# A change to a kernel

A Trainium2 kernel in Tile. Each change is traced through the code before it is run; then its result is given, and at the end why.

## The inputs

From the reference program:

~~~python
D_MODEL = 1024
BATCH = 1
SEQ = 1024
DEPTH = 1
D_MIX = D_MODEL
POOL_WINDOWS = (2, 4, 8, 16)
POOL_GROUPS = len(POOL_WINDOWS)
POOL_CH = 64
POOL_WIDTH = POOL_GROUPS * POOL_CH
MAX_WIN = max(POOL_WINDOWS)
HGRN_WIDTH = D_MIX - POOL_WIDTH
HGRN_HEAD_DIM = 128
HGRN_HEADS = HGRN_WIDTH // HGRN_HEAD_DIM
CHUNK = 64
D_FF = 4 * D_MODEL
RMS_EPS = 1e-5
IN_WIDTH = POOL_WIDTH + 4 * HGRN_WIDTH
kernel_name = "hymba_pool_hgrn2_hybrid"
_drawn_inputs = setup_inputs
def setup_inputs(seed: int = 0) -> dict:
    key = jax.random.key(seed)
    ks = jax.random.split(key, 12)
    f32 = jnp.float32
    x = jax.random.normal(ks[0], (BATCH, SEQ, D_MODEL), f32)
    norm_mix_g = 1.0 + 0.05 * jax.random.normal(ks[1], (DEPTH, D_MODEL), f32)
    w_in = jax.random.normal(ks[2], (DEPTH, D_MODEL, IN_WIDTH), f32) * D_MODEL ** -0.5
    pool_w = jax.random.normal(ks[3], (DEPTH, POOL_GROUPS, POOL_CH, POOL_CH), f32) * POOL_CH ** -0.5
    pool_scale = 1.0 + 0.1 * jax.random.normal(ks[4], (DEPTH, POOL_WIDTH), f32)
    hgrn_lb_logits = 0.5 * jax.random.normal(ks[5], (DEPTH, HGRN_WIDTH), f32)
    hgrn_norm_g = 1.0 + 0.05 * jax.random.normal(ks[6], (DEPTH, HGRN_WIDTH), f32)
    w_out = jax.random.normal(ks[7], (DEPTH, D_MIX, D_MODEL), f32) * D_MIX ** -0.5
    norm_mlp_g = 1.0 + 0.05 * jax.random.normal(ks[8], (DEPTH, D_MODEL), f32)
    w_up = jax.random.normal(ks[9], (DEPTH, D_MODEL, D_FF), f32) * D_MODEL ** -0.5
    w_down = jax.random.normal(ks[10], (DEPTH, D_FF, D_MODEL), f32) * D_FF ** -0.5
    final_norm_g = 1.0 + 0.05 * jax.random.normal(ks[11], (D_MODEL,), f32)
    return {"x": x, "norm_mix_g": norm_mix_g, "w_in": w_in, "pool_w": pool_w,
            "pool_scale": pool_scale, "hgrn_lb_logits": hgrn_lb_logits,
            "hgrn_norm_g": hgrn_norm_g, "w_out": w_out, "norm_mlp_g": norm_mlp_g,
            "w_up": w_up, "w_down": w_down, "final_norm_g": final_norm_g}
def setup_inputs(seed=0):
    import zlib
    import numpy as np
    out = dict(_drawn_inputs(seed))
    spreads = {}
    factors = {}
    for name, (base, spread) in spreads.items():
        noise = np.random.default_rng([zlib.crc32(name.encode()), seed]).standard_normal(out[name].shape)
        drawn = base * np.exp(spread * noise) if base else spread * noise
        out[name] = __import__('jax').numpy.asarray(drawn.astype(out[name].dtype))
    for name, factor in factors.items():
        out[name] = (out[name] * factor).astype(out[name].dtype)
    return out
~~~

## The kernel

This version passes the check below.

~~~python
from contextlib import ExitStack
import numpy as np
import concourse.bass as bass
import concourse.tile as tile
from concourse import mybir
from concourse.masks import make_identity
from concourse._compat import with_exitstack
F32 = mybir.dt.float32
F32R = mybir.dt.float32r
BF16 = mybir.dt.bfloat16
U8 = mybir.dt.uint8
AF = mybir.ActivationFunctionType
ALU = mybir.AluOpType
P = 128
S = 1024
D = 1024
NT = S // P
KT = D // P
POOL_W = 256
HW = 768
NH = 6
D_FF = 4096
EPS = 1e-5
WINDOWS = (2, 4, 8, 16)
PAD = 16
MIXED_AT = 3
LAGS = {"start": 9, "near": (3, 0), "level": 4, "64": 2, "keys": 3, "updates": 2, "output": 4}
WARM_UP = 14
MIX_ORDER = (2, 3, 4, 5, 6, 0, 1, 7)
LEVELS = (1, 2, 4, 8, 16, 32)
FF_GROUP = 4
N_GROUPS = D_FF // (P * FF_GROUP)
def storage_tile(chunk):
    return chunk // 2 + chunk % 2 * (NT // 2)
def storage_rows():
    order = np.empty((NT, P), np.int64)
    for c in range(NT):
        chunk = np.arange(c * P, (c + 1) * P)
        order[storage_tile(c)] = chunk[::-1] if c % 2 else chunk
    return order.reshape(S)
@with_exitstack
def kernel_body(
    ctx: ExitStack,
    tc: tile.TileContext,
    x: bass.AP,
    x_t: bass.AP,
    norm_mix_g: bass.AP,
    w_in: bass.AP,
    pool_w: bass.AP,
    pool_scale: bass.AP,
    hgrn_lb_logits: bass.AP,
    hgrn_norm_g: bass.AP,
    w_out: bass.AP,
    norm_mlp_g: bass.AP,
    w_up: bass.AP,
    w_down: bass.AP,
    final_norm_g: bass.AP,
    masks_in: bass.AP,
    pool_const: bass.AP,
    out: bass.AP,
):
    nc = tc.nc
    pe, act, dve, pool = nc.tensor, nc.scalar, nc.vector, nc.gpsimd
    const = ctx.enter_context(tc.tile_pool(name="const", bufs=1))
    big = ctx.enter_context(tc.tile_pool(name="big", bufs=4))
    psd = ctx.enter_context(tc.tile_pool(name="psd", bufs=3, space=bass.MemoryType.PSUM))
    pss = ctx.enter_context(tc.tile_pool(name="pss", bufs=2, space=bass.MemoryType.PSUM))
    psm = ctx.enter_context(tc.tile_pool(name="psm", bufs=3, space=bass.MemoryType.PSUM))
    def dense_ps(name):
        return psd.tile([P, 512], F32, tag="dense", name=name)
    def score_ps(name):
        return pss.tile([P, 512], F32, tag="score", name=name)
    def misc_ps(name):
        return psm.tile([P, 512], F32, tag="misc", name=name)
    ident = const.tile([P, P], F32, name="ident")
    make_identity(nc, ident)
    dmask = const.tile([P, 32], U8, name="dmask")
    lmask = const.tile([P, len(LEVELS) * 2, NT // 2, 32], U8, name="lmask")
    ones = const.tile([P, 32], F32, name="ones")
    pconst = const.tile([P, 2, PAD + 1], F32, name="pconst")
    nhalf = const.tile([P, NT], F32, name="nhalf")
    pool.memset(nhalf, -0.5)
    junk = const.tile([P, 512], BF16, name="junk")
    g1 = const.tile([P, KT], F32, name="g1")
    pscale = const.tile([P, 2], F32, name="pscale")
    hg = const.tile([P, NH], F32, name="hg")
    lbl = const.tile([P, NH], F32, name="lbl")
    lb = const.tile([P, NH], F32, name="lb")
    om = const.tile([P, NH], F32, name="om")
    pw = const.tile([P, 2, P], F32, name="pw")
    def bcast_row(row, name):
        t = const.tile([P, D], F32, tag="gb", name=name)
        nc.sync.dma_start(t, row.partition_broadcast(P))
        return t
    def split(hi, lo, src):
        act.copy(hi, src)
        dve.tensor_tensor(out=lo, in0=src, in1=hi.bitcast(F32), op=ALU.subtract)
    def mm3(ps, lhs, rhs, start, stop):
        (lh, ll), (rh, rl) = lhs, rhs
        pe.matmul(ps, lh, rh, start=start, stop=False)
        pe.matmul(ps, lh, rl, start=False, stop=False)
        pe.matmul(ps, ll, rh, start=False, stop=stop)
    def rstd_of(ss, n, width, small, name):
        ms = small.tile([P, n], F32, tag="ms", name=f"ms_{name}")
        dve.tensor_scalar(ms, ss, 1.0 / width, EPS, op0=ALU.mult, op1=ALU.add)
        r = small.tile([P, n], F32, tag="rstd", name=f"rstd_{name}")
        pool.tensor_tensor(out=r, in0=ms, in1=nhalf[:, :n], op=ALU.pow)
        return r
    def transposed(src, hi, lo, col, name):
        for b in range(2):
            pt = misc_ps(f"pt_{name}_{b}")
            for j in range(4):
                pe.transpose(pt[:, j * P:(j + 1) * P], src[:, (4 * b + j) * P:(4 * b + j + 1) * P], ident)
            pv = pt.rearrange("p (j t) -> p j t", j=4)
            split(hi[:, 4 * b:4 * b + 4, col:col + P], lo[:, 4 * b:4 * b + 4, col:col + P], pv)
    def big_pair(name):
        return [
            tuple(big.tile([P, KT, 512], F32R, tag="big", name=f"{name}_{part}{h}") for part in ("hi", "lo"))
            for h in range(2)
        ]
    small = ctx.enter_context(tc.tile_pool(name="small", bufs=4))
    wring = {"raw": [], "split": [], "n": 0}
    wring["raw"] += [ctx.enter_context(tc.tile_pool(name="wraw", bufs=2))] * 2
    wring["split"] += [ctx.enter_context(tc.tile_pool(name="wsplit", bufs=4))] * 4
    def load_w(src, shape, name, queue=nc.sync):
        n = wring["n"]
        wring["n"] += 1
        raw = wring["raw"][n % len(wring["raw"])].tile([P, *shape], F32, tag="raw", name=f"raw_{name}")
        queue.dma_start(raw, src)
        pool_ = wring["split"][n % len(wring["split"])]
        hi = pool_.tile([P, *shape], F32R, tag="whi", name=f"whi_{name}")
        lo = pool_.tile([P, *shape], F32R, tag="wlo", name=f"wlo_{name}")
        split(hi, lo, raw)
        return hi, lo
    w_in_v = w_in[0].rearrange("(j p) c -> p j c", p=P)
    w_up_v = w_up[0].rearrange("(j p) c -> p j c", p=P)
    mixp = tc.alloc_tile_pool(name="mixp", bufs=NH, side="right")
    mix = [None] * KT
    with ExitStack() as pa:
        ha = pa.enter_context(tc.tile_pool(name="ha", bufs=2))
        HALF = S // 2
        V0 = POOL_W + 2 * HW
        def strided(t, offset, dims):
            ap = t[:, :] if len(t.shape) == 2 else t.rearrange("p a b -> p (a b)")
            return bass.AP(ap.tensor, ap.offset + offset, [ap.ap[0], *[list(d) for d in dims]])
        def queries(t, m):
            return strided(t, m, [(HALF - m, 2), (2 * m, HALF // (2 * m)), (1, m)])
        def keys(t, m):
            return strided(t, 0, [(HALF + m, 2), (2 * m, HALF // (2 * m)), (1, m)])
        def sibling(t, of_keys, m):
            n = HALF // m
            off, step = (1, n - 1) if of_keys else (0, n + 1)
            return strided(t, off, [(step, 2), (2, n // 2), (0, m)])
        def v_weights(pair):
            c0 = V0 + pair * 256
            return [load_w(w_in_v[:, 4 * b:4 * b + 4, c0:c0 + 256], [4, 256], f"v{pair}_{b}") for b in range(2)]
        warm = small.tile([P, 1], F32, tag="ss", name="warm")
        act.activation(warm, nhalf[:, :1], AF.Square)
        act.dma_start(g1, norm_mix_g)
        dve.memset(junk, 0.0)
        for i in range(WARM_UP):
            pe.matmul(score_ps(f"warm_{i}"), junk[:, :P], junk, start=True, stop=True)
        x_t_v = x_t.rearrange("(j p) t -> p j t", p=P)
        def load_xt(h, b, tag, bufs=2):
            t = ha.tile([P, 2, HALF], F32, tag=tag, name=f"xt_{h}_{b}", bufs=bufs)
            nc.sync.dma_start(t, x_t_v[:, 2 * b:2 * b + 2, h * HALF:(h + 1) * HALF])
            return t
        def load_rows(i):
            t = ha.tile([P, D], F32, tag=("T", "Kn")[i % 2], name=f"xn_{i}", bufs=1)
            nc.sync.dma_start(t, x[0, i * P:(i + 1) * P, :])
            return t
        scores = ha.tile([P, NT, P], F32, name="scores", tag="scores", bufs=1)
        hT = big_pair("hT")
        vts = {}
        pool.memset(pw, 0.0)
        pool.memset(scores, 0.0)
        rms_col = const.tile([P, NT], F32, name="rms_col")
        rms_row = const.tile([P, S], F32, tag="gb", name="rms_row")
        def split_xt(t, h, b):
            for e in range(2):
                j = 2 * b + e
                hi, lo = hT[h][0][:, j, :], hT[h][1][:, j, :]
                act.activation(hi, t[:, e, :], AF.Copy, scale=g1[:, j:j + 1])
                dve.scalar_tensor_tensor(
                    out=lo, in0=t[:, e, :], scalar=g1[:, j:j + 1], in1=hi.bitcast(F32), op0=ALU.mult, op1=ALU.subtract
                )
        def row_scales(h, tiles):
            ss = small.tile([P, 4], F32, tag="sso", name=f"ssx_{h}")
            for i, t in enumerate(tiles):
                squares = ha.tile([P, D], BF16, tag="pair", name=f"squares_{h}_{i}", bufs=3)
                act.activation(squares, t, AF.Square, accum_out=ss[:, i:i + 1])
            ms = small.tile([P, 4], F32, tag="ms", name=f"msx_{h}")
            dve.tensor_scalar(ms, ss, 1.0 / D, EPS, op0=ALU.mult, op1=ALU.add)
            r = rms_col[:, 4 * h:4 * h + 4]
            pool.tensor_tensor(out=r, in0=ms, in1=nhalf[:, :4], op=ALU.pow)
            rb = ha.tile([P, 4, P], F32, tag="pair", name=f"rb_{h}", bufs=3)
            dve.tensor_copy(rb, r[:, :, None].to_broadcast([P, 4, P]))
            pt = misc_ps(f"pt_rms_{h}")
            for i in range(4):
                pe.transpose(pt[:, i * P:(i + 1) * P], rb[:, i, :], ident)
            act.copy(rms_row[:, h * HALF:(h + 1) * HALF], pt)
        def finish(work):
            while True:
                try:
                    next(work)
                except StopIteration as end:
                    return end.value
        def dense_V(pair, ws, i):
            if i == 0:
                for hd in (2 * pair, 2 * pair + 1):
                    vts[hd] = ha.tile([P, NT, P], F32, tag="V", name=f"V_{hd}", bufs=3)
            ps = dense_ps(f"ps_v{pair}_{i}")
            for e in range(2):
                h, c = hT[(i + e) // 4], ((i + e) % 4) * P
                for j in range(KT):
                    w = ws[j // 4]
                    mm3(
                        ps[:, e * 256:(e + 1) * 256],
                        (h[0][:, j, c:c + P], h[1][:, j, c:c + P]),
                        (w[0][:, j % 4, :], w[1][:, j % 4, :]),
                        j == 0, j == KT - 1,
                    )
                    if j % 2:
                        yield
            return ps
        def scaled_V(pair, ps, i):
            for hd in range(2):
                for e in range(2):
                    act.activation(
                        vts[2 * pair + hd][:, i + e, :], ps[:, e * 256 + hd * P:e * 256 + (hd + 1) * P],
                        AF.Copy, scale=rms_col[:, i + e:i + e + 1],
                    )
        def col_tile(c0, name):
            return load_w(w_in_v[:, :, c0:c0 + P], [KT, P], name)
        def dense_T(dst, w, h, name):
            ps = dense_ps(f"ps_{name}_{h}")
            for j in range(KT):
                mm3(ps, (w[0][:, j, :], w[1][:, j, :]), (hT[h][0][:, j, :], hT[h][1][:, j, :]), j == 0, j == KT - 1)
                yield
            rv, pv = rms_row[:, h * HALF:(h + 1) * HALF], ps
            if len(dst.shape) == 3:
                rv, pv = rv.rearrange("p (c t) -> p c t", t=P), pv.rearrange("p (c t) -> p c t", t=P)
            dve.tensor_tensor(out=dst, in0=pv, in1=rv, op=ALU.mult)
            return ps
        def gated(t, w, h, name):
            sl = t[:, h * HALF:(h + 1) * HALF]
            ps = yield from dense_T(sl, w, h, name)
            act.activation(ps, sl, AF.Sigmoid)
            dve.tensor_tensor(out=sl, in0=ps, in1=sl, op=ALU.mult)
        def forget(f, k, w, h, hd):
            f, k = (t[:, h * HALF:(h + 1) * HALF] for t in (f, k))
            yield from dense_T(k, w, h, f"f{hd}")
            act.activation(f, k, AF.Sigmoid)
            act.activation(k, k, AF.Sigmoid, scale=-1.0)
            dve.tensor_scalar(k, k, om[:, hd:hd + 1], None, op0=ALU.mult)
            pool.tensor_scalar(f, f, om[:, hd:hd + 1], lb[:, hd:hd + 1], op0=ALU.mult, op1=ALU.add)
        def head_tiles(hd):
            return [ha.tile([P, S], F32, tag=tag, name=f"{tag}_{hd}") for tag in "QFK"]
        def gate_input(hd):
            return ha.tile([P, S], F32, tag="G", name=f"g_{hd}", bufs=1)
        def q_weights(hd):
            return col_tile(POOL_W + hd * P, f"q_{hd}")
        def f_weights(hd):
            return col_tile(POOL_W + HW + hd * P, f"f{hd}")
        xts, xns, w0 = {}, [], []
        for b, tag in enumerate("QQKK"):
            xts[0, b] = load_xt(0, b, tag)
            split_xt(xts[0, b], 0, b)
            if b < 2:
                c0 = V0
                w0.append(load_w(w_in_v[:, 4 * b:4 * b + 4, c0:c0 + 256], [4, 256], f"v0_{b}"))
        xns = [load_rows(i) for i in range(4)]
        wq = q_weights(0)
        for b, tag in enumerate("FFGS"):
            xts[1, b] = load_xt(1, b, tag, 2 if tag == "F" else 1)
            if b == 1:
                wf = f_weights(0)
            split_xt(xts[1, b], 1, b)
        xns += [load_rows(i) for i in range(4, NT)]
        pool.memset(ones, 1.0)
        mraw = ha.tile([P, len(LEVELS) * 2 + 1, 32], mybir.dt.int32, tag="Kn", name="mraw", bufs=1)
        nc.sync.dma_start(mraw, masks_in)
        nc.sync.dma_start(pconst, pool_const)
        nc.sync.dma_start(pscale, pool_scale)
        nc.sync.dma_start(hg, hgrn_norm_g)
        nc.sync.dma_start(lbl, hgrn_lb_logits)
        for k in range(2):
            for e in range(2):
                nc.sync.dma_start(pw[e * 64:(e + 1) * 64, k, e * 64:(e + 1) * 64], pool_w[0, 2 * k + e])
        for li in range(0, 2 * len(LEVELS), 2):
            act.copy(lmask[:, li:li + 2], mraw[:, li:li + 2, None, :].to_broadcast([P, 2, NT // 2, 32]))
        act.copy(dmask, mraw[:, 2 * len(LEVELS), :])
        mx = small.tile([P, NH], F32, tag="lbt", name="lb_shift")
        dve.tensor_tensor(out=mx, in0=lbl, in1=lbl, op=ALU.subtract)
        ex = small.tile([P, NH], F32, tag="lbt", name="lb_exp")
        act.activation(ex, mx, AF.Exp)
        rc = small.tile([P, NH], F32, tag="lbt", name="lb_rcp")
        dve.reciprocal(rc, ex)
        sm = small.tile([P, NH], F32, tag="lbt", name="lb_soft")
        dve.tensor_tensor(out=sm, in0=ex, in1=rc, op=ALU.mult)
        dve.tensor_tensor(out=lb, in0=sm, in1=sm, op=ALU.subtract)
        dve.tensor_scalar(om, lb, -1.0, 1.0, op0=ALU.mult, op1=ALU.add)
        q, f, k = head_tiles(0)
        for h in range(2):
            vps = [finish(dense_V(0, w0, i)) for i in (4 * h, 4 * h + 2)]
            row_scales(h, xns[4 * h:4 * h + 4])
            for e, ps in enumerate(vps):
                scaled_V(0, ps, 4 * h + 2 * e)
            finish(gated(q, wq, h, "q_0"))
            finish(forget(f, k, wf, h, 0))
        def column_sums(ps, terms, cols):
            for g in range(4):
                pe.matmul(ps[g * 32:(g + 1) * 32, cols], ones, terms[:, :, g, :], start=True, stop=True)
        def hgrn(hd, q, f, k, vt):
            sc = scores
            d0 = ha.tile([P, S], F32, tag="pair", name=f"d0_{hd}", bufs=3)
            dve.tensor_tensor(out=d0, in0=q, in1=k, op=ALU.mult)
            dve.tensor_tensor(out=q, in0=q, in1=f, op=ALU.mult)
            d1 = ha.tile([P, HALF], F32, tag="pair", name=f"d1_{hd}", bufs=3)
            dve.tensor_tensor(
                out=d1.rearrange("p (a n m) -> p a n m", a=2, m=1), in0=queries(q, 1), in1=keys(k, 1), op=ALU.mult
            )
            dec = ha.tile([P, S], F32, tag="T", name=f"dec_{hd}", bufs=1)
            t_m, off = deepen(q, k, f, dec, 0, 1)
            ps = score_ps(f"sc_{hd}_near")
            yield LAGS["near"][0]
            column_sums(ps, d0.rearrange("p (c g x) -> p c g x", g=4, x=32), slice(0, 256))
            yield LAGS["near"][1]
            column_sums(ps, d1.rearrange("p (c g x) -> p c g x", g=4, x=16), slice(256, 384))
            for g in range(4):
                pr = slice(g * 32, (g + 1) * 32)
                dve.copy_predicated(
                    sc[pr, :, pr], dmask[pr, None, :].to_broadcast([32, NT, 32]),
                    ps[pr, :256].rearrange("p (c x) -> p c x", x=32),
                )
                dve.copy_predicated(
                    strided(sc[pr], 1 + g * 32, [(HALF - 1, 2), (P, NT // 2), (2, 16)]),
                    lmask[pr, 0:2, :, g % 2 * 16:g % 2 * 16 + 16],
                    ps[pr, 256:384].rearrange("p (a c x) -> p a c x", a=2, x=16),
                )
            for li, m in enumerate(LEVELS[1:], 1):
                if m > 2:
                    t_m, off = deepen(q, k, t_m, dec, off, m // 2)
                kq = ha.tile([P, 2, HALF], F32, tag="pair", name=f"kq_{hd}_{m}", bufs=3)
                ks, qs = kq[:, 0, :], kq[:, 1, :].rearrange("p (a j x) -> p a j x", a=2, x=P // 2)
                act.copy(strided(ks, 0, [(m, 2), (2 * m, HALF // (2 * m)), (1, m)]), keys(k, m))
                act.copy(qs.rearrange("p a j (n m) -> p a (j n) m", m=m), queries(q, m))
                yield LAGS["level"]
                ps = score_ps(f"sc_{hd}_{m}")
                for c in range(NT // 2):
                    for g in range(2):
                        pe.matmul(
                            strided(ps[g * 64:(g + 1) * 64], c * 32, [(128, 2), (1, 32)]),
                            ks[:, c * P + g * 64:c * P + (g + 1) * 64], qs[:, :, c, g * 32:(g + 1) * 32],
                            start=True, stop=True,
                        )
                for g in range(2):
                    pr = slice(g * 64, (g + 1) * 64)
                    for a in range(2):
                        dve.copy_predicated(
                            strided(sc[pr], g * 64 + (a * HALF or m), [(P, NT // 2), (2 * m, 32 // m), (1, m)]),
                            lmask[pr, 2 * li + a, :, :].rearrange("p j (n m) -> p j n m", m=m),
                            ps[pr, a * P:(a + 1) * P].rearrange("p (j n m) -> p j n m", j=NT // 2, m=m),
                        )
            t_m, off = deepen(q, k, t_m, dec, off, 32)
            yield LAGS["64"]
            ps = score_ps(f"sc_{hd}_64")
            for i in (0, 4, 1, 5, 2, 6, 3, 7):
                a = i // 4 * 64
                pe.matmul(
                    ps[a:a + 64, i * 64:(i + 1) * 64], k[:, i * P + a:i * P + a + 64],
                    q[:, i * P + 64 - a:i * P + P - a], start=True, stop=True,
                )
            act.copy(sc[:64, :4, 64:], ps[:64, :256].rearrange("p (c t) -> p c t", c=4))
            act.copy(sc[64:, 4:, :64], ps[64:, 256:].rearrange("p (c t) -> p c t", c=4))
            t_m, off = deepen(q, k, t_m, dec, off, 64)
            kn = ha.tile([P, NT, P], F32, tag="Kn", name=f"kn_{hd}", bufs=1)
            st = ha.tile([P, NT, P], F32, tag="S", name=f"st_{hd}", bufs=1)
            yield LAGS["keys"]
            for b in range(2):
                pt = misc_ps(f"ptk_{hd}_{b}")
                for c in range(4 - b):
                    t0 = (4 * b + c) * P
                    pe.transpose(pt[:, c * P:(c + 1) * P], k[:, t0:t0 + P], ident)
                act.copy(kn[:, 4 * b:4 * b + 4 - b, :], pt[:, :(4 - b) * P].rearrange("p (c t) -> p c t", c=4 - b))
            yield LAGS["updates"]
            pus = []
            for b in range(2):
                pu = misc_ps(f"pu_{hd}_{b}")
                for c in range(4 - b):
                    i = 4 * b + c
                    pe.matmul(pu[:, c * P:(c + 1) * P], kn[:, i, :], vt[:, i, :], start=True, stop=True)
                pus.append(pu)
            for c in range(NT - 1):
                i, nxt = storage_tile(c), storage_tile(c + 1)
                u = pus[i // 4][:, (i % 4) * P:(i % 4 + 1) * P]
                if c == 0:
                    dve.tensor_copy(st[:, nxt, :], u)
                else:
                    dve.scalar_tensor_tensor(
                        out=st[:, nxt, :], in0=st[:, i, :], scalar=t_m[:, i:i + 1], in1=u, op0=ALU.mult, op1=ALU.add,
                    )
            yield LAGS["output"]
            on = ha.tile([P, NT, P], F32, tag="Kn", name=f"on_{hd}", bufs=1)
            for b in range(2):
                po = misc_ps(f"po_{hd}_{b}")
                for c in range(4):
                    i = 4 * b + c
                    pe.matmul(po[:, c * P:(c + 1) * P], sc[:, i, :], vt[:, i, :], start=True, stop=i == 0)
                    if i:
                        pe.matmul(po[:, c * P:(c + 1) * P], q[:, i * P:(i + 1) * P], st[:, i, :], start=False, stop=True)
                ss = small.tile([P, 4], F32, tag="sso", name=f"sso_{hd}_{b}")
                for c in range(4):
                    act.activation(junk[:, :P], po[:, c * P:(c + 1) * P], AF.Square, accum_out=ss[:, c:c + 1])
                r = rstd_of(ss, 4, P, small, f"o_{hd}_{b}")
                dve.tensor_tensor(
                    out=on[:, 4 * b:4 * b + 4, :], in0=po.rearrange("p (c t) -> p c t", c=4),
                    in1=r[:, :, None].to_broadcast([P, 4, P]), op=ALU.mult,
                )
            return on
        def deepen(q, k, t_m, dec, off, m):
            n = S // (2 * m)
            dve.tensor_tensor(out=queries(q, m), in0=queries(q, m), in1=sibling(t_m, False, m), op=ALU.mult)
            dve.tensor_tensor(out=keys(k, m), in0=keys(k, m), in1=sibling(t_m, True, m), op=ALU.mult)
            tv = t_m.rearrange("p (n two) -> p n two", two=2)
            nxt = dec[:, off:off + n]
            dve.tensor_tensor(out=nxt, in0=tv[:, :, 0], in1=tv[:, :, 1], op=ALU.mult)
            return nxt, off + n
        def mixed(hd, on, gate):
            t = mixp.tile([P, S], F32, tag="mix", name=f"mix_{2 + hd}")
            for b in range(2):
                pt = misc_ps(f"pto_{hd}_{b}")
                for c in range(4):
                    pe.transpose(pt[:, c * P:(c + 1) * P], on[:, 4 * b + c, :], ident)
                sl = slice(b * 512, (b + 1) * 512)
                dve.scalar_tensor_tensor(
                    out=t[:, sl], in0=pt, scalar=hg[:, hd:hd + 1], in1=gate[:, sl], op0=ALU.mult, op1=ALU.mult
                )
            mix[2 + hd] = t
        def by_chunk(ap, h):
            v = ap.rearrange("p (c two t) -> p c two t", two=2, t=P)[:, :, h, :]
            return v[:, :, ::-1] if h else v
        def pool_input(kt):
            u = ha.tile([P, S], F32, tag="GQ"[kt], name=f"u_{kt}", bufs=1 + kt)
            w = col_tile(kt * P, f"pool{kt}")
            for h in range(2):
                yield from dense_T(by_chunk(u, h), w, h, f"pool{kt}")
            wins = [ha.tile([P, S], F32, tag=tag, name=f"win{tag}_{kt}") for tag in "KF"]
            prev = u
            for lev in range(2 * kt + 2):
                sh = 1 << lev
                w = wins[lev % 2]
                dve.tensor_copy(w[:, :sh], prev[:, :sh])
                dve.tensor_tensor(out=w[:, sh:], in0=prev[:, sh:], in1=prev[:, :S - sh], op=ALU.add)
                prev = w
            for e in range(2):
                pr = slice(e * 64, (e + 1) * 64)
                w = wins[e]
                dve.tensor_tensor(out=w[pr, :PAD], in0=w[pr, :PAD], in1=pconst[pr, kt, :PAD], op=ALU.mult)
                dve.scalar_tensor_tensor(
                    out=u[pr, :], in0=w[pr, :], scalar=pconst[pr, kt, PAD:], in1=u[pr, :],
                    op0=ALU.mult, op1=ALU.subtract,
                )
            return u
        def pool_output(kt, u):
            t = ha.tile([P, S], F32, tag="V", name=f"mix_{kt}", bufs=3)
            for b in range(2):
                ps = misc_ps(f"psp_{kt}_{b}")
                pe.matmul(ps, pw[:, kt, :], u[:, b * 512:(b + 1) * 512], start=True, stop=True)
                for h in range(2):
                    c0 = h * 512 + b * 256
                    dve.tensor_scalar(
                        t[:, c0:c0 + 256].rearrange("p (c t) -> p c t", t=P), by_chunk(ps, h),
                        pscale[:, kt:kt + 1], None, op0=ALU.mult,
                    )
            mix[kt] = t
        def beside(hd):
            if hd + 1 < NH:
                heads[hd + 1] = q, f, k = head_tiles(hd + 1)
                wq = q_weights(hd + 1)
                for h in range(2):
                    yield from gated(q, wq, h, f"q_{hd + 1}")
                wf = f_weights(hd + 1)
                for h in range(2):
                    yield from forget(f, k, wf, h, hd + 1)
                if hd % 2 == 1:
                    pair = (hd + 1) // 2
                    vw = v_weights(pair)
                    for i in range(0, NT, 2):
                        ps = yield from dense_V(pair, vw, i)
                        scaled_V(pair, ps, i)
            else:
                u0 = yield from pool_input(0)
                u1 = yield from pool_input(1)
            gates[hd] = g = gate_input(hd)
            wg = col_tile(POOL_W + 3 * HW + hd * P, f"g_{hd}")
            for h in range(2):
                yield from gated(g, wg, h, f"g_{hd}")
                if hd + 1 == NH:
                    pool_output(h, (u0, u1)[h])
        heads, gates = {0: (q, f, k)}, {}
        with tc.manual_schedule(engines={mybir.EngineType.PE}):
            chain = hgrn(0, *heads[0], vts[0])
            lag = next(chain) + LAGS["start"]
            for hd in range(NH):
                work = beside(hd)
                step = 0
                while lag is not None:
                    for _ in range(lag):
                        next(work, None)
                    if step == MIXED_AT and hd:
                        mixed(hd - 1, on, gates[hd - 1])
                    step += 1
                    try:
                        lag = next(chain)
                    except StopIteration as end:
                        on, lag = end.value, None
                if hd + 1 < NH:
                    chain = hgrn(hd + 1, *heads[hd + 1], vts[hd + 1])
                    lag = next(chain)
                finish(work)
            mixed(NH - 1, on, gates[NH - 1])
        def row_block(src, r0, n, c0, name):
            return load_w(src[r0 * P:(r0 + n) * P, c0:c0 + 512].rearrange("(j p) c -> p j c", p=P), [n, 512], name)
        def out_weights(dh):
            blocks = [None] * (KT // 2)
            for j in MIX_ORDER[:-1:2]:
                blocks[j // 2] = row_block(w_out[0], j // 2 * 2, 2, dh * 512, f"wo_{dh}_{j // 2}")
            return blocks
        ws = out_weights(0)
        mT = big_pair("mT")
        for h in range(2):
            for j in MIX_ORDER:
                split(mT[h][0][:, j, :], mT[h][1][:, j, :], mix[j][:, h * 512:(h + 1) * 512])
    mixp.release()
    with ExitStack() as pb:
        xb = pb.enter_context(tc.tile_pool(name="xb", bufs=8, reuse_waits="tile"))
        wring["raw"].append(pb.enter_context(tc.tile_pool(name="wraw_b", bufs=1, reuse_waits="tile")))
        wring["split"] += [pb.enter_context(tc.tile_pool(name="wsplit_b", bufs=2, reuse_waits="tile"))] * 2
        hb = pb.enter_context(tc.tile_pool(name="hb", bufs=1, side="right", reuse_waits="tile"))
        xs = []
        for i in range(NT):
            t = xb.tile([P, D], F32, tag="x", name=f"x_{i}")
            nc.sync.dma_start(t, x[0, i * P:(i + 1) * P, :])
            xs.append(t)
        g2 = bcast_row(norm_mlp_g, "g2")
        sss = [small.tile([P, 2], F32, tag="ss2", name=f"ss2_{i}", bufs=8) for i in range(NT)]
        def rstd_of_parts(parts, name):
            for n, ss in enumerate(parts):
                t = small.tile([P, 1], F32, tag="part", name=f"ms{n}_{name}", bufs=8)
                if n == 0:
                    dve.tensor_scalar(t, ss, 1.0 / D, EPS, op0=ALU.mult, op1=ALU.add)
                else:
                    dve.scalar_tensor_tensor(out=t, in0=ss, scalar=1.0 / D, in1=ms, op0=ALU.mult, op1=ALU.add)
                ms = t
            r = small.tile([P, 1], F32, tag="rstd", name=f"rstd_{name}")
            pool.tensor_tensor(out=r, in0=ms, in1=nhalf[:, :1], op=ALU.pow)
            return r
        hns = []
        def mlp_input(i):
            transposed(hns[i], *h2T[i // 4], (i % 4) * P, f"h2_{i}")
        h2T = None
        for dh in range(2):
            if dh:
                ws = out_weights(dh)
            cs = slice(dh * 512, (dh + 1) * 512)
            pso = {}
            for i in range(NT):
                ahead = [i] if i > 1 else [0, 1] if i == 0 else []
                for e in ahead:
                    pso[e] = dense_ps(f"ps_o_{dh}_{e}")
                for n, j in enumerate(MIX_ORDER):
                    w = ws[j // 2]
                    for e in ahead:
                        m, c = mT[e // 4], (e % 4) * P
                        mm3(pso[e], (m[0][:, j, c:c + P], m[1][:, j, c:c + P]), (w[0][:, j % 2, :], w[1][:, j % 2, :]), n == 0, n == KT - 1)
                ps = pso[i]
                dve.tensor_tensor(out=xs[i][:, cs], in0=ps, in1=xs[i][:, cs], op=ALU.add)
                act.activation(junk, xs[i][:, cs], AF.Square, accum_out=sss[i][:, dh:dh + 1])
                if dh:
                    r = rstd_of_parts([sss[i][:, e:e + 1] for e in range(2)], f"n2_{i}")
                    hn = hb.tile([P, D], F32, tag="hid", name=f"hn_{i}", bufs=8)
                    dve.scalar_tensor_tensor(out=hn, in0=xs[i], scalar=r, in1=g2, op0=ALU.mult, op1=ALU.mult)
                    hns.append(hn)
                    if i == 4:
                        h2T = big_pair("h2T")
                    for n in {4: (0, 1), 5: (2,), 6: (3,)}.get(i, ()):
                        mlp_input(n)
        gf = bcast_row(final_norm_g[None, :], "gf")
        for g in range(N_GROUPS):
            hid = [
                tuple(hb.tile([P, S], F32R, tag="hid", name=f"hid{part}_{g}_{a}", bufs=8) for part in "hl")
                for a in range(FF_GROUP)
            ]
            wus = [load_w(w_up_v[:, :, (g * FF_GROUP + a) * P:(g * FF_GROUP + a + 1) * P], [KT, P], f"wu_{g}_{a}") for a in range(FF_GROUP)]
            order = [(a, h) for h in range(2) for a in range(FF_GROUP)] if g == 0 else [(a, h) for a in range(FF_GROUP) for h in range(2)]
            for a, h in order:
                ps = dense_ps(f"ps_u_{g}_{a}_{h}")
                w = wus[a]
                for j in range(KT):
                    mm3(ps, (w[0][:, j, :], w[1][:, j, :]), (h2T[h][0][:, j, :], h2T[h][1][:, j, :]), j == 0, j == KT - 1)
                r = hb.tile([P, 512], F32, tag="relu", name=f"relu_{g}_{a}_{h}", bufs=2)
                act.activation(r, ps, AF.Relu)
                sl = slice(h * 512, (h + 1) * 512)
                sq = hb.tile([P, 512], F32, tag="sq", name=f"sq_{g}_{a}_{h}", bufs=2)
                dve.tensor_tensor(out=sq, in0=ps, in1=r, op=ALU.mult)
                split(hid[a][0][:, sl], hid[a][1][:, sl], sq)
                if g == h == 0:
                    for n in ((4,), (5, 6), (7,), ())[a]:
                        mlp_input(n)
            wds = [
                [row_block(w_down[0], g * FF_GROUP + 2 * b, 2, dh * 512, f"wd_{g}_{dh}_{b}") for b in range(2)]
                for dh in range(2)
            ]
            last = g == N_GROUPS - 1
            pieces = [(i, c0, 512) for c0 in (0, 512) for i in range(NT)]
            if last:
                pieces = [(i, c0, n) for i in range(NT) for c0, n in ([(0, 512), (512, 512)] if i + 1 < NT else [(0, 512), (512, 256), (768, 256)])]
            for i, c0, n in pieces:
                cs = slice(c0, c0 + n)
                ps = dense_ps(f"ps_d_{g}_{c0}_{i}")[:, :n]
                c = slice(i * P, (i + 1) * P)
                for a in range(FF_GROUP):
                    w = wds[c0 // 512][a // 2]
                    wc = slice(c0 % 512, c0 % 512 + n)
                    mm3(ps, (hid[a][0][:, c], hid[a][1][:, c]), (w[0][:, a % 2, wc], w[1][:, a % 2, wc]), a == 0, a == FF_GROUP - 1)
                dve.tensor_tensor(out=xs[i][:, cs], in0=ps, in1=xs[i][:, cs], op=ALU.add)
                if not last:
                    continue
                if c0 == 0:
                    sss[i] = []
                    y = [hb.tile([P, 512], F32, tag=tag, name=f"y{tag}_{i}", bufs=2) for tag in ("relu", "sq")]
                ss = small.tile([P, 1], F32, tag="ss3", name=f"ss3_{i}_{c0}")
                act.activation(junk[:, :n], xs[i][:, cs], AF.Square, accum_out=ss)
                sss[i].append(ss)
                dve.tensor_tensor(out=y[c0 // 512][:, wc], in0=xs[i][:, cs], in1=gf[:, cs], op=ALU.mult)
                if c0 + n == D:
                    r = rstd_of_parts(sss[i], f"n3_{i}")
                    dve.tensor_scalar(y[0], y[0], r, None, op0=ALU.mult)
                    act.mul(y[1], y[1], r)
                    for oh in range(2):
                        (nc.sync, act)[oh].dma_start(out[0, i * P:(i + 1) * P, oh * 512:(oh + 1) * 512], y[oh])
_INS = [
    "x", "x_t", "norm_mix_g", "w_in", "pool_w", "pool_scale", "hgrn_lb_logits", "hgrn_norm_g",
    "w_out", "norm_mlp_g", "w_up", "w_down", "final_norm_g",
]
_BY_COLUMN = ["norm_mix_g", "pool_scale", "hgrn_lb_logits", "hgrn_norm_g"]
_OUTS = [((1, S, D), "float32")]
def _constants():
    s, col = np.arange(P)[:, None], np.arange(32)[None, :]
    masks = np.zeros((P, 2 * len(LEVELS) + 1, 32), np.int32)
    for li, m in enumerate(LEVELS):
        for odd in range(2):
            masks[:, 2 * li + odd, :] = s // m == 2 * ((s // 64 * 32 + col) // m) + odd
    masks[:, -1, :] = s % 32 == col
    pc = np.zeros((P, 2, PAD + 1), np.float32)
    for kt in range(2):
        for e in range(2):
            win = WINDOWS[2 * kt + e]
            pc[e * 64:(e + 1) * 64, kt, :PAD] = win / np.minimum(np.arange(PAD) + 1, win)
            pc[e * 64:(e + 1) * 64, kt, PAD] = 1.0 / win
    return {"masks": masks, "pool_const": pc}
def kernel(**inputs):
    import concourse.bacc as _bacc
    import concourse.tile as _tile
    from concourse import mybir as _mybir
    from concourse.bass_utils import run_bass_kernel_spmd as _run
    nc = _bacc.Bacc("TRN2", target_bir_lowering=False, num_devices=1)
    arrays, args = {}, []
    order = storage_rows()
    given = {n: np.ascontiguousarray(inputs[n]) for n in _INS if n != "x_t"}
    given["x"] = np.ascontiguousarray(given["x"][:, order])
    given["x_t"] = np.ascontiguousarray(given["x"][0].T)
    for n in _BY_COLUMN:
        given[n] = np.ascontiguousarray(given[n].reshape(-1, P).T)
    given = {n: given[n] for n in _INS}
    for name, a in {**given, **_constants()}.items():
        arrays[f"in_{name}_dram"] = a
        args.append(nc.dram_tensor(f"in_{name}_dram", a.shape, _mybir.dt.from_np(a.dtype), kind="ExternalInput").ap())
    for i, (shape, dtype) in enumerate(_OUTS):
        dt = _mybir.dt.from_np(np.dtype(dtype))
        args.append(nc.dram_tensor(f"out_{i}_dram", shape, dt, kind="ExternalOutput").ap())
    with _tile.TileContext(nc) as tc:
        kernel_body(tc, *args)
    r = _run(nc, [arrays], core_ids=[0])
    return np.ascontiguousarray(r.results[0]["out_0_dram"][:, np.argsort(order)])
~~~

## The check

Each version is built for the chip and then run in the instruction-level simulator with its race detector on. The run must end, and the outputs must be finite and agree with the reference within bounds. A version can fail by a data race, a semaphore race, a deadlock, NaN or inf, wrong values, a read of memory that it has not written, or a refusal by the build. The simulator fills memory that was never written with NaN and refuses most reads of bytes that still belong to an earlier tile. Tile gives a tile its slot at its first write; tiles of one tag take their slots in the order in which the code first writes them, while other ready work may be reordered; a deadlock over slots is found when the kernel is built.

## Change 1, to the kernel above

~~~diff
--- before.py
+++ after.py
@@ -25,7 +25,7 @@
 PAD = 16
 MIXED_AT = 3
 LAGS = {"start": 9, "near": (3, 0), "level": 4, "64": 2, "keys": 3, "updates": 2, "output": 4}
-WARM_UP = 14
+WARM_UP = 10
 MIX_ORDER = (2, 3, 4, 5, 6, 0, 1, 7)
 LEVELS = (1, 2, 4, 8, 16, 32)
 FF_GROUP = 4
@@ -163,7 +163,9 @@
         x_t_v = x_t.rearrange("(j p) t -> p j t", p=P)
         def load_xt(h, b, tag, bufs=2):
             t = ha.tile([P, 2, HALF], F32, tag=tag, name=f"xt_{h}_{b}", bufs=bufs)
-            nc.sync.dma_start(t, x_t_v[:, 2 * b:2 * b + 2, h * HALF:(h + 1) * HALF])
+            for e in range(2 if h == b == 0 else 1):
+                js = slice(e, e + 1) if h == b == 0 else slice(0, 2)
+                nc.sync.dma_start(t[:, js], x_t_v[:, 2 * b + js.start:2 * b + js.stop, h * HALF:(h + 1) * HALF])
             return t
         def load_rows(i):
             t = ha.tile([P, D], F32, tag=("T", "Kn")[i % 2], name=f"xn_{i}", bufs=1)
@@ -213,11 +215,12 @@
             for e in range(2):
                 h, c = hT[(i + e) // 4], ((i + e) % 4) * P
                 for j in range(KT):
-                    w = ws[j // 4]
+                    per = KT // len(ws)
+                    w = ws[j // per]
                     mm3(
                         ps[:, e * 256:(e + 1) * 256],
                         (h[0][:, j, c:c + P], h[1][:, j, c:c + P]),
-                        (w[0][:, j % 4, :], w[1][:, j % 4, :]),
+                        (w[0][:, j % per, :], w[1][:, j % per, :]),
                         j == 0, j == KT - 1,
                     )
                     if j % 2:
@@ -264,11 +267,9 @@
             return col_tile(POOL_W + HW + hd * P, f"f{hd}")
         xts, xns, w0 = {}, [], []
         for b, tag in enumerate("QQKK"):
+            w0.append(load_w(w_in_v[:, 2 * b:2 * b + 2, V0:V0 + 256], [2, 256], f"v0_{b}"))
             xts[0, b] = load_xt(0, b, tag)
             split_xt(xts[0, b], 0, b)
-            if b < 2:
-                c0 = V0
-                w0.append(load_w(w_in_v[:, 4 * b:4 * b + 4, c0:c0 + 256], [4, 256], f"v0_{b}"))
         xns = [load_rows(i) for i in range(4)]
         wq = q_weights(0)
         for b, tag in enumerate("FFGS"):
~~~

### Trace

Step 1. The hunks in order.
- `WARM_UP` 14 to 10: fewer matmuls from `junk` into tag "score" (pool `pss`, 2 banks).
- `load_xt`: for h = b = 0 the one load becomes two DMAs of [P, 1, 512] into `t[:, js]`; other calls keep one.
- `dense_V`: `per = KT // len(ws)` replaces the constant 4, for `ws[j // per]` and index `j % per`.
- Prologue loop: `w0` now receives one `load_w` per b, four loads of shape [2, 256], each before its `load_xt`. The two [4, 256] loads and the local `c0` go away. Tags touched: "raw" (2 slots), "whi" and "wlo" (4 slots each).

Step 2. Warm-up. `dve.memset(junk, 0.0)` still precedes `pe.matmul(score_ps(...), junk[:, :P], junk, start=True, stop=True)`. Ten score tiles alternate over two slots, nothing reads them, and each starts its own group. The later score tiles also write with `start=True`. Nothing depends on the count, so this is timing only.

Step 3. `load_xt`. For h = b = 0: e = 0 gives js = slice(0, 1), destination `t[:, 0:1]`, source `x_t_v[:, 0:1, 0:512]`. e = 1 gives slice(1, 2) and source rows 1:2. For any other pair, `range(1)` gives js = slice(0, 2) and source `2b:2b+2`. Both sides have shape [P, 1, 512] or [P, 2, 512]. Are the two DMAs ordered with the readers? `split_xt` reads `t[:, e, :]`, and Tile records each write of the tile, so each reader waits for the DMA that wrote its bytes. The two DMAs write disjoint bytes, so their order with each other is immaterial. Covered.

Step 4. `dense_V` indices. With pair 0, len(ws) = 4 and per = 2: j = 0 reads `w0[0]` index 0, j = 3 reads `w0[1]` index 1, j = 7 reads `w0[3]` index 1. The load b covers rows 2b and 2b+1, columns V0:V0+256, which matches. For later pairs `v_weights` returns 2 blocks, per = 4, and indices are as before. Values are right.

Step 5. Names. `V0` is assigned at the head of the block, before the loop. The removed `c0` was read only in the removed call; `v_weights`, `col_tile`, `pool_output`, `row_block` and the `pieces` loop bind their own. No NameError.

Step 6. Tag "raw", 2 slots. Order of first writes: v0_0, v0_1, v0_2, v0_3, q_0, f0. v0_2's DMA waits for the split of v0_0, which needs its whi and wlo slots (the first of four). v0_3 waits for v0_1's split likewise. q_0 waits for v0_2's split and f0 for v0_3's. Those four splits have free slots in "whi" and "wlo", so the raw DMAs all get through.

Step 7. Tags "whi" and "wlo", 4 slots each. `wring["split"]` holds the same pool four times, `bufs=4`, so there are exactly four slots per tag. A slot is sized to the largest tile of the tag (8·128·4 = 4096 B), and a [2, 256] tile of 2048 B still takes a whole one. Before the change the prologue wrote v0_0, v0_1, q_0, f0: four tiles, a full fit. Now it writes v0_0, v0_1, v0_2, v0_3, q_0, f0: six tiles. So q_0 is the fifth and needs one of the V tiles released. When does that happen?

Step 8. Readers of the V tiles. The driver loop is:
`for h in range(2): vps = [finish(dense_V(0, w0, i)) for i in (4 * h, 4 * h + 2)]`, then `row_scales`, `scaled_V`, `gated(q, wq, h, "q_0")`, `forget(f, k, wf, h, 0)`.
h = 0 runs dense_V for i = 0 and 2; h = 1 runs it for i = 4 and 6. Each call runs j = 0..7 and so reads all four of `w0`. The last reader of every v0_b is therefore a matmul into ps_v0_6. None of the four slots can be released before that.

Step 9. Could the scheduler issue ps_v0_4 and ps_v0_6 ahead of the q_0 work? This part lies outside `tc.manual_schedule`, so PE work may be reordered where ready. The accumulators, though, all come from `dense_ps`, tag "dense", `bufs=3`. The code first writes them in this order: ps_v0_0, ps_v0_2, ps_q_0_0, ps_f0_0, ps_v0_4, ps_v0_6, ps_q_0_1, ps_f0_1. Tiles of one tag are first written in that order. So ps_v0_4 cannot be first written before ps_q_0_0 is.

Step 10. The first write of ps_q_0_0 is `mm3(ps, (w[0][:, j, :], w[1][:, j, :]), ...)` in `dense_T`, whose stationary operand is whi_q_0. whi_q_0 is written by `act.copy(hi, src)` in `split`. The chain is:
- the `act.copy` into whi_q_0 needs a whi slot, so it needs a V tile released;
- that release needs the matmuls into ps_v0_6;
- ps_v0_6 follows ps_f0_0 and ps_q_0_0 in tag "dense";
- ps_q_0_0 needs whi_q_0.
This is a closed cycle. It does not depend on timing: no whi slot outside the four exists (the `wsplit_b` pool is opened only in the second phase).

Step 11. Could any V slot be free earlier, for instance if one block were not read in h = 1? In `dense_V(0, w0, 4)`, e = 0 uses `hT[1]` and columns 0:128 with all j, and j // 2 covers 0, 1, 2, 3. All four blocks are live. The old order needed no release before h = 1 ended, since q_0 and f0 held slots 3 and 4; that explains why two V blocks worked.

Step 12. Remaining places. Space: no tag grows, since [2, 256] is smaller than the maximum of its tag. PSUM use is unchanged. The "Q" and "K" tiles of `load_xt` keep their order and bufs. Nothing else is found.

Step 13. Weighing. Indices and slices are correct, and no race appears. The one fault is the slot cycle of steps 7 to 10. It is certain on every schedule and met while Tile allocates slots, before the simulator runs, so no value or NaN outcome can precede it. The forecast is a deadlock over the "whi" slots, found at the build.

Verdict before the run: it deadlocks (chance of passing: 3 in 100).

### Result

The version deadlocked.

~~~text
DeadlockException: Deadlock detected!
Tile whi_q_0_196 (needed by I-198, InstTensorCopy from kernel.py::96) is waiting for a slot of tag 'whi' of pool 'wsplit' (bufs=4); all of that tag's slots are held by whi_v0_0_139, whi_v0_1_152, whi_v0_2_164, whi_v0_3_176.
Tile raw_q_1_654 (needed by I-655, InstDMACopy from kernel.py::129) is waiting for a slot of tag 'raw' of pool 'wraw' (bufs=2); all of that tag's slots are held by raw_f0_208, raw_q_0_194.
Tile g2_3667 (needed by I-3668, InstDMACopy from kernel.py::93) is waiting for a slot of tag 'gb' of pool 'const' (bufs=1); all of that tag's slots are held by rms_row_136.
If the tiles on a line above must be live at the same time, raise bufs= for their tag or give some of them another tag.
  line 684, in kernel: with _tile.TileContext(nc) as tc:
~~~

## Trying a fix

Steps 7 to 10 name this cycle: whi_q_0 finds all four "whi" slots held by the whi tiles of v0_0 to v0_3. The lines for raw_q_1 and g2 are downstream waits. The repair puts two quarter loads into each [4, 256] split pair, so four pairs again suffice.

~~~diff
--- before.py
+++ after.py
@@ -268,5 +268,14 @@
         xts, xns, w0 = {}, [], []
         for b, tag in enumerate("QQKK"):
-            w0.append(load_w(w_in_v[:, 2 * b:2 * b + 2, V0:V0 + 256], [2, 256], f"v0_{b}"))
+            if b % 2 == 0:
+                wring["n"] += 1
+                w0.append(tuple(
+                    wring["split"][0].tile([P, 4, 256], F32R, tag=part, name=f"{part}_v0_{b // 2}")
+                    for part in ("whi", "wlo")
+                ))
+            raw = wring["raw"][0].tile([P, 2, 256], F32, tag="raw", name=f"raw_v0_{b}")
+            nc.sync.dma_start(raw, w_in_v[:, 2 * b:2 * b + 2, V0:V0 + 256])
+            js = slice(b % 2 * 2, b % 2 * 2 + 2)
+            split(w0[-1][0][:, js], w0[-1][1][:, js], raw)
             xts[0, b] = load_xt(0, b, tag)
             split_xt(xts[0, b], 0, b)
~~~

The prologue now fills two V pairs, q_0 and f0: four slots in each split tag, with no larger space total. len(w0) is 2, so per is 4 and block j // 4 holds row j at j % 4. The counter advances twice for V, as in the passing kernel, so later pool choices match. Four raw tiles share two slots, each released by its own split. The remaining risk is a fault hidden behind the build stop, which appears small. Chance of passing: 93 in 100.

The patched version passed the check.

The run confirms that filling two [4, 256] pairs by halves removes the slot cycle, and no second fault appeared; the patched version was not run on a chip. The patch cures the fault. It gives up only the four separate split pairs, so `per` is now always 4. Another place is `bufs=6` for `wsplit`, at 16 KiB more per partition, untested for space. No hunk was tested alone.

## Why change 1 failed

The deciding rule, that tiles of one tag are first written in code order, is the check's own; it binds the accumulators even outside `tc.manual_schedule`. Before the change the prologue's split tiles exactly filled their slots, so none had to be released before the last V matmul.

On a chip. The build stops while the instructions are being ordered, so no program exists and nothing reaches a chip.

The trace in hindsight. The forecast was right, for the real cause; steps 7 to 10 decided it. Recounted and holding: 4096 B for an eight-by-128 tile, 2048 B for [2, 256], the eight dense tiles in the order given, and `per` = 2 for four blocks. The message bears out step 6, since the raw tiles of q_0 and f0 did get slots. Of the trace's cleared hunks, the warm-up count and the split `load_xt` stand unchanged in the patched version, which passed. The `dense_V` hunk also stands, but with two blocks it gives the old constant 4, so its indices for four blocks rest on the code alone.

To carry over. When a load is cut into more tiles of one tag, count the tiles first written before the earliest release and compare with `bufs`, taking into account that each smaller tile still uses a whole slot. If the count is larger, take the last readers of the held tiles and ask whether they wait, through their data or through the slot order of any tag, PSUM tags included, for the tile that lacks a slot; if they do, there is a deadlock.
